# A change to a kernel

A Trainium2 kernel in raw Bass for eight cores. Each change is traced through the code before it is run; then its result is given, and at the end why.

## The inputs

From the reference program:

~~~python
D_MODEL = 1024
BATCH = 16
SEQ = 2048
DEPTH = 1
CHUNK = 64
CONV_CH = D_MODEL
CONV_WIDTH = 31
RET_HEADS = 4
RET_DK = D_MODEL // RET_HEADS
RET_DV = 2 * RET_DK
RET_QK = RET_HEADS * RET_DK
RET_V = RET_HEADS * RET_DV
FFN_HIDDEN = 2816
FFN_CONV_WIDTH = 3
PLE_DIM = 256
ROPE_BASE = 10000.0
LN_EPS = 1e-5
DEEPNORM_ALPHA = (2.0 * DEPTH) ** 0.25
DEEPNORM_BETA = (8.0 * DEPTH) ** -0.25
SPLIT_IDX = (
    CONV_CH,
    2 * CONV_CH,
    2 * CONV_CH + RET_QK,
    2 * CONV_CH + 2 * RET_QK,
    2 * CONV_CH + 2 * RET_QK + RET_V,
    2 * CONV_CH + 2 * RET_QK + 2 * RET_V,
    2 * CONV_CH + 2 * RET_QK + 2 * RET_V + D_MODEL,
)
IN_COLS = 2 * CONV_CH + 2 * RET_QK + 2 * RET_V + 2 * D_MODEL
def setup_inputs(seed: int = 0) -> dict:
    key = jax.random.key(seed)
    ks = jax.random.split(key, 32)
    f32 = jnp.float32
    L = DEPTH
    x = jax.random.normal(ks[0], (BATCH, SEQ, D_MODEL), f32)
    offsets = jax.random.randint(ks[1], (BATCH, 1), 0, 64) * CHUNK
    positions = (offsets + jnp.arange(SEQ, dtype=jnp.int32)[None, :]).astype(jnp.int32)
    p = jax.random.normal(ks[2], (DEPTH, BATCH, SEQ, PLE_DIM), f32)
    beta = DEEPNORM_BETA
    def gain(k, shape):
        return 1.0 + 0.05 * jax.random.normal(k, shape, f32)
    def small(k, shape):
        return 0.02 * jax.random.normal(k, shape, f32)
    return {
        'x': x,
        'positions': positions,
        'p': p,
        'ln0_g': gain(ks[3], (D_MODEL,)),
        'ln0_b': small(ks[4], (D_MODEL,)),
        'w_in': jax.random.normal(ks[5], (L, D_MODEL, IN_COLS), f32) * D_MODEL ** -0.5,
        'b_gate': small(ks[6], (L, 2, D_MODEL)),
        'conv_dw_w': jax.random.normal(ks[7], (L, CONV_WIDTH, CONV_CH), f32) * CONV_WIDTH ** -0.5,
        'conv_dw_b': small(ks[8], (L, CONV_CH)),
        'conv_ln_g': gain(ks[9], (L, CONV_CH)),
        'conv_ln_b': small(ks[10], (L, CONV_CH)),
        'w_conv_o': _xavier(ks[11], (L, CONV_CH, D_MODEL), beta),
        'b_conv_o': small(ks[12], (L, D_MODEL)),
        'ret_gn_g': gain(ks[13], (L, RET_HEADS, RET_DV)),
        'w_ret_o': _xavier(ks[14], (L, RET_V, D_MODEL), beta),
        'w_out': _xavier(ks[15], (L, D_MODEL, D_MODEL), beta),
        'ln1_g': gain(ks[16], (L, D_MODEL)),
        'ln1_b': small(ks[17], (L, D_MODEL)),
        'w_ffn_up': _xavier(ks[18], (L, D_MODEL, 2 * FFN_HIDDEN), beta),
        'ffn_dw_w': jax.random.normal(ks[19], (L, FFN_CONV_WIDTH, 2 * FFN_HIDDEN), f32) * FFN_CONV_WIDTH ** -0.5,
        'ffn_dw_b': small(ks[20], (L, 2 * FFN_HIDDEN)),
        'w_ffn_down': _xavier(ks[21], (L, FFN_HIDDEN, D_MODEL), beta),
        'w_ple': _xavier(ks[22], (L, PLE_DIM, D_MODEL), beta),
        'w_ple_gate': jax.random.normal(ks[23], (L, D_MODEL, D_MODEL), f32) * D_MODEL ** -0.5,
        'b_ple_gate': small(ks[24], (L, D_MODEL)),
        'ln2_g': gain(ks[25], (L, D_MODEL)),
        'ln2_b': small(ks[26], (L, D_MODEL)),
    }
~~~

## The kernel

This version passes the check below. Parts that the changes do not touch are left out, as marked.

~~~python
import contextlib
import numpy as np
import concourse.bass as bass
import concourse.mybir as mybir
from concourse.bass_utils import run_bass_kernel_spmd
F32 = mybir.dt.float32
BF16 = mybir.dt.bfloat16
I32 = mybir.dt.int32
AF = mybir.ActivationFunctionType
ALU = mybir.AluOpType
NCORES = 8
D = 1024
SEQ = 2048
TB = 512
NBLK = 8
TOK = 4096
H = 4
NJ = 22
EPS = 1e-5
ALPHA = 2.0 ** 0.25
# ... lines 21 to 38 left out
WALL = _wall()
WIDX = {k: i for i, k in enumerate(WALL)}
NW = len(WALL)
# ... lines 42 to 46 left out
    for i, key in enumerate(WALL):
# ... lines 48 to 116 left out
    P = np.zeros((128, NP), np.float32)
# ... lines 118 to 140 left out
class Ring:
# ... lines 142 to 147 left out
    def take(self, key):
        assert key not in self.at, key
        self.at[key] = (self.count % self.n, self.count // self.n)
        self.count += 1
    def slot(self, key):
        return self.at[key][0]
    def full(self, key):
        s, turn = self.at[key]
        return self.fulls[s], turn + 1
    def freed(self, key):
        s, turn = self.at[key]
        return self.frees[s], turn + 1
# ... lines 160 to 164 left out
    def full_sem(self, key):
        return self.fulls[self.at[key][0]]
    def free_sem(self, key):
        return self.frees[self.at[key][0]]
def build_nc(nblk=NBLK):
# ... lines 170 to 182 left out
    out_d = nc.dram_tensor("out", [TOK, D], F32, kind="ExternalOutput").ap()
    ROWV = {"g0": 0, "b0": 1, "g1": 2, "b1": 3, "g2": 4, "b2": 5, "bpg": 6}
    with contextlib.ExitStack() as st:
# ... lines 186 to 189 left out
        def sem(name):
            return st.enter_context(nc.semaphore(name))
# ... lines 192 to 198 left out
        GV = sb("GV", [128, D], F32)
        BV = sb("BV", [128, D], F32)
# ... lines 201 to 203 left out
        XFS = sb("XFS", [128, 10240], BF16)
        UM = sb("UM", [128, 8 * 544], BF16)
        UH = sb("UH", [128, 8, 30], BF16)
        CS = sb("CS", [128, 2, TB], F32)
        RET = sb("RET", [128, 23296], BF16)
        Y32 = sb("Y32", [128, 8, TB], F32)
        FR = sb("FR", [128, 8, TB], F32)
        BA = sb("BA", [128, 8, TB], BF16)
        T = sb("T", [128, 4, D], F32)
# ... lines 213 to 219 left out
        XB = XFS[:, 0:4096].rearrange("p (t c) -> p t c", t=4)
        FC = XFS[:, 4096:8192].bitcast(F32).rearrange("p (s t) -> p s t", s=4)
        SBF = XFS[:, 8192:10240].rearrange("p (s d e) -> p s d e", s=2, d=2)
        U = UM[:].rearrange("p (f t) -> p f t", f=8)
# ... lines 224 to 233 left out
        HID = RET[:, 0:NJ * TB].rearrange("p (j t) -> p j t", j=NJ)
        URA = RET[:, 11264:11264 + 8640].rearrange("p (s g t) -> p s g t", s=4, g=4)
        URB = XFS[:, 0:8640].rearrange("p (s g t) -> p s g t", s=4, g=4)
# ... lines 237 to 244 stand in the diff
            "r0": RET[:, 0:4096].bitcast(F32), "r1": RET[:, 4096:8192].bitcast(F32),
            "ra": RET[:, 11264:15360].bitcast(F32), "rb": RET[:, 15360:19456].bitcast(F32),
# ... lines 247 to 260 stand in the diff
        ZH = ZHT[:, :].rearrange("p (c t) -> p c t", c=44)
        COS = CS[:, 0, :]
        SIN = CS[:, 1, :]
        def pc(name, f=None, n=1):
            o, w = PCOLS[name]
            if f is None:
                return PAR[:, o:o + w]
            return PAR[:, o + f:o + f + n]
        def lnc(kind, tt, c, n=1):
            o = 128 + kind * 64 + tt * 16 + c
            return SMALL[:, o:o + n]
# ... lines 272 to 274 left out
        P = Ring(nc, st, "ps", 8)
        def bank(key):
            return PS[P.slot(key)]
        def bankb(key):
            return PS[P.slot(key)][:].bitcast(BF16)
        c_par, c_mk, c_id = sem("par_here"), sem("mask_here"), sem("ident_here")
        ones_made, cw_made, cw_kept = sem("ones_made"), sem("conv_weights_made"), sem("conv_weights_kept")
        negh_made, id4_made = sem("negh_made"), sem("id4_made")
# ... lines 283 to 289 stand in the diff
        x_here = [sem("x_here%d" % i) for i in range(4)]
        h_gone = [sem("h_gone%d" % i) for i in range(4)]
        r_here = [sem("res_here%d" % i) for i in range(4)]
        o_gone = [sem("o_gone%d" % i) for i in range(4)]
        pos_here, p_here = sem("pos_here"), sem("p_here")
        gv_here, bv_here = sem("gv_here"), sem("bv_here")
        l_var = [sem("ln%d_var" % i) for i in range(3)]
        l_rs = [sem("ln%d_rstd" % i) for i in range(3)]
# ... lines 298 to 308 stand in the diff
        ta_made, tp_made, tb_made, mix_made = sem("ga_tanh"), sem("ga_plus"), sem("gb_tanh"), sem("mix_made")
        f_corr, f_acc, f_conv, f_silu, f_hid = sem("ffn_halo"), sem("ffn_acc"), sem("ffn_conv"), sem("ffn_silu"), sem("ffn_hid")
        g_tanh, t_add = sem("pgate_tanh"), sem("ple_add")
# ... lines 312 to 317 stand in the diff
        for b in range(nblk):
            if b > 0 and b + 1 < nblk:
                GSEQ.append(("g0", b + 1))
                BSEQ.append(("b0", b + 1))
            GSEQ += [("g1", b), ("bpg", b), ("g2", b)]
            BSEQ += [("b1", b), ("b2", b)]
        def gv_at(name, b):
            return gv_here, 16 * (GSEQ.index((name, b)) + 1)
        def bv_at(name, b):
            return bv_here, 16 * (BSEQ.index((name, b)) + 1)
# ... lines 328 to 345 left out
        def cast_done(k):
            n = sum(1 for j in range(k + 1) if by_dve(j) == by_dve(k))
            return (dve_cast if by_dve(k) else act_cast), n
# ... lines 349 to 357 left out
        def _(pe):
            def take(key):
                P.take(key)
                if P.turn(key):
                    pe.wait_ge(*P.before(key))
                return PS[P.slot(key)]
            def chunk(b, name, kt, last):
                n = len(wq)
                s = n % NSLOT
                wq.append((b, name))
                wlast.append(last)
                wslot.append(s)
                wprev.append(owner.get(s))
                owner[s] = n
                k = len(staged)
                if k < len(JOBS) and WALL[JOBS[k][1]] == name and JOBS[k][0] == (k >= NW) and (k < NW or b == 1):
                    wturn.append(None)
                    staged.append(n)
                    pe.wait_ge(*cast_done(k))
                else:
                    loads[s] += 1
                    wturn.append(loads[s])
                    pe.wait_ge(w_full[s], 16 * loads[s])
                return WR[:, s, :].rearrange("p (k c) -> p k c", k=kt)
# ... lines 382 to 385 left out
            def pair(b, name, i, X, keys):
                W = chunk(b, (name, i), 8, keys[1])
                for q in range(2):
                    bk = take(keys[q])
# ... lines 390 to 399 left out
            def h1t(b, tt):
# ... lines 401 to 425 left out
            def conv(b):
                for f in range(8):
                    key = ("dw", b, f)
                    if b == 0:
                        pe.wait_ge(cw_made, f // 2 + 1)
                        W = CWB[:, 64 * (f // 2):64 * (f // 2) + 64, :]
# ... lines 432 to 438 stand in the diff
                            ins = pe.matmul(bk[32 * g:32 * g + 32, :], lhsT=W[:, (f % 2) * 32 + g * 8 + kq, :],
                                            rhs=UR[f // 4][:, f % 4, g, 4 * kq:4 * kq + 512], start=kq == 0, stop=kq == 7)
                    ins.then_inc(P.full_sem(key), 1)
# ... lines 442 to 448 stand in the diff
                        ins = pe.matmul(bk[:], lhsT=ONB[:], rhs=X[:, f, :], start=f == 0, stop=f == 7)
                    ins.then_inc(P.full_sem(key), 1)
            def head_qk(b, h, which):
                keys = [("qk", b, h, which, d) for d in range(2)]
                pair(b, "qk"[which], h, BB, keys)
            def head_vg(b, h, part):
                W = [chunk(b, ("vg"[part], h, kq), 4, ("vg", b, h, part, 3)) for kq in range(2)]
                for tt in range(4):
# ... lines 457 to 459 left out
                    bk = take(key)
# ... lines 461 to 464 left out
            def scores(b, h):
# ... lines 466 to 474 left out
                for c in range(2):
                    key = ("sc", b, h, c)
                    bk = take(key)
# ... lines 478 to 482 left out
                    ins.then_inc(P.full_sem(key), 1)
            def sums(b, h, c):
                n = 4 * b + h
# ... lines 486 to 492 stand in the diff
                        ins = pe.matmul(bk[:], lhsT=KZ[:, 2 * c + jt, d * 128:(d + 1) * 128], rhs=VV[:, 2 * c + jt, :],
                                        start=jt == 0, stop=jt == 1)
                    ins.then_inc(P.full_sem(key), 1)
                pe.wait_ge(*P.freed(("sc", b, h, c)))
                inter = c == 1 or not first(b)
                if c == 1:
                    pe.wait_ge(sb1_made, 2 * n + 2)
                elif inter:
                    pe.wait_ge(sb0_made, 2 * (4 * nonfirst(b) + h) + 2)
                for it in range(2):
                    tt = 2 * c + it
                    key = ("y", b, h, tt)
                    bk = take(key)
# ... lines 506 to 526 left out
            def gate_co(b, mp):
                Wg = chunk(b, ("ga", mp), 8, ("ga", b, 2 * mp + 1))
                Wc = chunk(b, ("co", mp), 8, ("co", b, 2 * mp + 1))
                for q in range(2):
                    m = 2 * mp + q
                    cols = slice(q * 128, (q + 1) * 128)
                    bk = take(("ga", b, m))
# ... lines 534 to 536 left out
                    bk = take(("co", b, m))
# ... lines 538 to 544 left out
            for b in range(nblk):
# ... lines 546 to 575 left out
                for m in range(8):
                    key = ("ro", b, m)
                    W = chunk(b, ("ro", m), 16, key)
                    bk = take(key)
# ... lines 580 to 584 left out
                W = {}
                for tt in range(4):
                    for half in range(2):
# ... lines 588 to 593 left out
                        bk = take(key)
# ... lines 595 to 605 left out
                for jp in range(11):
                    Wu = [chunk(b, (("ug", "uv")[part], jp), 8, ("up", b, jp * 2 + 1, part)) for part in range(2)]
                    for q in range(2):
                        for part in range(2):
                            key = ("up", b, jp * 2 + q, part)
                            bk = take(key)
# ... lines 612 to 623 left out
                for half in range(2):
                    W = [chunk(b, ("pg", half, kq), 4, ("pg", b, half, 3)) for kq in range(2)]
                    for tt in range(4):
                        tok = slice(tt * 128, (tt + 1) * 128)
                        key = ("pg", b, half, tt)
                        bk = take(key)
# ... lines 630 to 632 left out
                        if half == 0 and tt == 0:
                            pe.wait_ge(*P.freed(("pt", b)))
                        key = ("pp", b, half, tt)
                        bk = take(key)
                        for k in range(2):
                            ins = pe.matmul(bk[:], lhsT=PT[:, k, tok], rhs=Wp[:, k, half * 512:(half + 1) * 512], start=k == 0, stop=k == 1)
                        ins.then_inc(P.full_sem(key), 1)
                    if half == 0 and b + 1 < nblk:
# ... lines 641 to 646 stand in the diff
                        W = chunk(b, ("dn", half, c), 4, used)
                        if c == 0:
                            bks = [take(k) for k in keys]
                        pe.wait_ge(f_hid, NJ * b + 4 * c + nj)
                        for tt in range(4):
# ... lines 652 to 654 left out
                            if c == 5:
                                ins.then_inc(P.full_sem(keys[tt]), 1)
                            elif tt == 3:
                                ins.then_inc(dn_used, 1)
# ... lines 659 to 667 stand in the diff
                return
            last = wlast[p]
            if last[0] is dn_used:
                eng.wait_ge(*last)
            else:
                eng.wait_ge(*P.full(last))
# ... lines 674 to 676 left out
        def _(act):
            def cast(b, i):
                if (b, i) not in JOBS:
                    return
                k = JOBS.index((b, i))
                assert not by_dve(k)
                act.wait_ge(*stage_full(k))
                slot_free(act, staged[k])
                act.activation(out=WR[:, wslot[staged[k]], :], in_=stage_of(k), func=AF.Copy).then_inc(act_cast, 1)
            def normalise(kind, b, tt):
                act.wait_ge(l_rs[kind], 4 * b + tt + 1)
                act.activation(out=T[:, tt, :], in_=T[:, tt, :], func=AF.Identity, bias=lnc(kind, tt, 15),
                               scale=lnc(kind, tt, 14)).then_inc(l_norm[kind], 1)
# ... lines 690 to 699 left out
            def conv_gate(b, f):
                key = ("cg", b, f)
                act.wait_ge(*P.full(key))
                if f >= 4:
                    act.wait_ge(*P.freed(("cv", b, f - 4)))
                elif b > 0 and f == 2:
                    act.wait_ge(mix_made, 8 * b)
                act.activation(out=FC[:, f % 4, :], in_=bank(key)[:], func=AF.Tanh, scale=0.5).then_inc(P.free_sem(key), 1)
            def conv_out(b, f):
                key = ("dw", b, f)
                act.wait_ge(*P.full(key))
# ... lines 711 to 721 stand in the diff
                act.activation(out=ST[:, 0, :], in_=bank(key)[:], func=AF.Copy)
                act.activation(out=ST[:, 1, :], in_=bank(key)[:], func=AF.Square).then_inc(P.free_sem(key), 1)
            def conv_silu(b):
                act.preload_act_table_set("sqrt_and_others")
                act.wait_ge(*P.freed(("e", b)))
                act.activation(out=ST[:, 1, :], in_=ST[:, 1, :], func=AF.Sqrt, bias=pc("eps", 0)).then_inc(ln_sd, 1)
# ... lines 728 to 782 left out
            def kz_out(b, h):
# ... lines 784 to 788 left out
                act.activation(out=kz[:, 1, :, :], in_=kb[:, 1, :, :], func=AF.Copy, scale=pc("zs", 2 * h + 1)).then_inc(P.free_sem(key), 1)
            def ga_tanh(b, m):
                key = ("ga", b, m)
                act.wait_ge(*P.full(key))
                if m >= 4:
# ... lines 794 to 804 stand in the diff
                xt_out(0, tt)
            cast(0, 3)
            cast(0, 4)
            cast(0, 5)
            for f in range(8):
                conv_gate(0, f)
                if f % 2 == 1:
                    cast(0, 5 + f)
                    cast(0, 6 + f)
            rope(0)
            act.wait_ge(c_par, 16)
# ... lines 816 to 824 stand in the diff
                for h in range(H + 1):
                    if h >= 1:
# ... lines 827 to 867 left out
                    if h in (2, 3) and b + 1 < nblk:
                        normalise(0, b + 1, 2 * (h - 2))
                        normalise(0, b + 1, 2 * (h - 2) + 1)
                if b == 0:
                    act.wait_ge(*cast_done(44))
                for m in range(8):
# ... lines 874 to 885 stand in the diff
                    normalise(1, b, 0)
                    normalise(1, b, 1)
                    normalise(1, b, 2)
# ... lines 889 to 944 left out
                for i in range(8):
# ... lines 946 to 949 left out
                    if i == 3:
                        cast(b, 83)
                    if i == 7:
                        for k in range(84, 89):
                            cast(b, k)
# ... lines 955 to 962 stand in the diff
            def step(ins):
                ins.then_inc(v_step, 1)
                done[0] += 1
            def settle():
                dve.wait_ge(v_step, done[0])
            def tt2(out, in0, in1, op):
                return dve.tensor_tensor(out=out, in0=in0, in1=in1, op=op)
            def stt(out, in0, scalar, in1, op0, op1):
                return dve.scalar_tensor_tensor(out=out, in0=in0, scalar=scalar, in1=in1, op0=op0, op1=op1)
            def stats(kind, b, tt):
# ... lines 973 to 975 left out
                dve.bn_aggr(out=lnc(kind, tt, 12, 2), in_=lnc(kind, tt, 0, 12)).then_inc(l_var[kind], 1)
            def x_stats(b, tt):
                if b == 0:
                    dve.wait_ge(x0_here[tt], 16)
# ... lines 980 to 992 stand in the diff
            def u_halo(b):
                dve.memset(U[:, :, 542:544], 0.0)
                if first(b):
                    dve.memset(U[:, :, 0:30], 0.0).then_inc(halo_u, 1)
                else:
                    settle()
                    dve.tensor_copy(out=U[:, :, 0:30], in_=UH[:]).then_inc(halo_u, 1)
# ... lines 1000 to 1004 left out
            def u_keep(b):
                if b + 1 < nblk and not first(b + 1):
                    dve.wait_ge(*P.freed(("cv", b, 7)))
                    step(dve.tensor_copy(out=UH[:], in_=U[:, :, 512:542]))
            def cast(i):
                assert by_dve(i)
                dve.wait_ge(*stage_full(i))
                slot_free(dve, staged[i])
# ... lines 1013 to 1022 stand in the diff
                dve.wait_ge(*P.freed(km))
                tt2(ST[:, 1, :], bank(ke)[:], ST[:, 1, :], ALU.subtract).then_inc(P.free_sem(ke), 1)
# ... lines 1025 to 1062 left out
            def rotate(b, h, which):
# ... lines 1064 to 1073 left out
                tt2(FC[:, 2, :], bank(kb)[:], COS, ALU.mult).then_inc(P.free_sem(kb), 1)
                tt2(FC[:, 3, :], bank(ka)[:], SIN, ALU.mult).then_inc(P.free_sem(ka), 1)
            def masks(b, h):
                for c in range(2):
                    key = ("sc", b, h, c)
                    dve.wait_ge(*P.full(key))
                    tt2(SD[:, c, 0:256], bank(key)[:, 0:256], MK[:, h, :], ALU.mult)
# ... lines 1081 to 1092 stand in the diff
                        dve.wait_ge(sb1_made, 2 * n + d + 1)
                    else:
                        dve.wait_ge(sb0_made, 2 * (4 * nonfirst(b) + h) + d + 1)
                    stt(SF[:, h, d, :], SF[:, h, d, :], GC[h], bank(key)[:], ALU.mult, ALU.add).then_inc(P.free_sem(key), 1)
# ... lines 1097 to 1121 left out
            def wo_out(b, tt):
                dve.wait_ge(r_here[tt], 16 * (b + 1))
                for half in range(2):
                    key = ("wo", b, tt, half)
                    dve.wait_ge(*P.full(key))
                    hs = slice(half * 512, half * 512 + 512)
# ... lines 1128 to 1137 left out
            def dn_out(b, half):
                hs = slice(half * 512, half * 512 + 512)
                for tt in range(4):
                    key = ("dn", b, half, tt)
                    dve.wait_ge(*P.full(key))
                    dve.wait_ge(t_add, 8 * b + 4 * half + tt + 1)
                    stt(T[:, tt, hs], bank(key)[:], float(1.0 / ALPHA), T[:, tt, hs], ALU.mult, ALU.add).then_inc(P.free_sem(key), 1)
            def out_stats(b, tt):
                dve.wait_ge(*P.freed(("dn", b, 0, tt)))
# ... lines 1147 to 1154 stand in the diff
            step(dve.tensor_scalar(out=pc("cdw"), in0=pc("cdw"), scalar1=0.5, scalar2=None, op0=ALU.mult))
            step(tt2(ID4[:], IDB[:, 0:32], IDB[:, 32:64], ALU.add))
            settle()
# ... lines 1158 to 1167 stand in the diff
            u_keep(0)
            rope_arg(0)
            for f in range(8):
# ... lines 1171 to 1174 left out
            for b in range(nblk):
# ... lines 1176 to 1269 left out
                for j in range(NJ):
                    A = A2[:, j % 4, :, :]
                    keys = [("up", b, j, part) for part in range(2)]
# ... lines 1273 to 1288 left out
                def bias(i):
                    half, tt = i // 4, i % 4
# ... lines 1291 to 1297 left out
                def ple(i):
                    half, tt = i // 4, i % 4
                    key = ("pp", b, half, tt)
                    hs = slice(half * 512, half * 512 + 512)
# ... lines 1302 to 1307 left out
                for i in range(8):
# ... lines 1309 to 1311 left out
                    if i == 4 and b + 1 < nblk:
                        conv_var(b + 1)
                ple(7)
                if b + 1 < nblk:
# ... lines 1316 to 1332 stand in the diff
            def step(ins):
                ins.then_inc(p_step, 1)
                done[0] += 1
            def settle():
                pool.wait_ge(p_step, done[0])
            def tt2(out, in0, in1, op):
                return pool.tensor_tensor(out=out, in0=in0, in1=in1, op=op)
# ... lines 1340 to 1372 left out
            def load_g(name):
                i = ROWV[name]
                pool.dma_start(out=GV[:], in_=gb_d[i:i + 1, :].partition_broadcast(128)).then_inc(gv_here, 16)
            def load_b(name):
                i = ROWV[name]
                pool.dma_start(out=BV[:], in_=gb_d[i:i + 1, :].partition_broadcast(128)).then_inc(bv_here, 16)
            def rows(b, tt):
                r0 = b * TB + tt * 128
                return slice(r0, r0 + 128)
            def h_make(b, tt):
                pool.wait_ge(l_norm[0], 4 * b + tt + 1)
                pool.wait_ge(*gv_at("g0", g0_of(b)))
                pool.wait_ge(*bv_at("b0", g0_of(b)))
                step(tt2(T[:, tt, :], T[:, tt, :], GV[:], ALU.mult))
                settle()
                tt2(T[:, tt, :], T[:, tt, :], BV[:], ALU.add).then_inc(h_made, 1)
                h_store(b, tt)
            def h_store(b, tt):
                pool.wait_ge(*h_at(b, tt))
                pool.dma_start(out=hs_d[rows(b, tt), :], in_=T[:, tt, :]).then_inc(h_gone[tt], 16)
            def out_make(b, tt):
# ... lines 1394 to 1398 left out
                tt2(T[:, tt, :], T[:, tt, :], BV[:], ALU.add).then_inc(o_made, 1)
                out_store(b, tt)
            def out_store(b, tt):
                pool.wait_ge(o_made, 4 * b + tt + 1)
                pool.dma_start(out=out_d[rows(b, tt), :], in_=T[:, tt, :]).then_inc(o_gone[tt], 16)
            def x_load(b, tt):
# ... lines 1405 to 1411 stand in the diff
            def ga_plus(b, m):
                pool.wait_ge(*P.freed(("ga", b, m)))
                pool.tensor_scalar(out=FC[:, m % 4, :], in0=FC[:, m % 4, :], scalar1=1.0, scalar2=1.0, op0=ALU.add,
                                   op1=ALU.mult).then_inc(tp_made, 1)
            def h1_add(b, tt):
                pool.wait_ge(xb1_made, 4 * b + tt + 1)
                tt2(T[:, tt, :], T[:, tt, :], BV[:], ALU.add).then_inc(h1_made, 1)
            pool.dma_start(out=IDB[:], in_=id_d).then_inc(c_id, 16)
            pool.memset(NEGH[:], -0.5).then_inc(negh_made, 1)
            load_g("g0")
            load_b("b0")
# ... lines 1423 to 1438 stand in the diff
                    if h < H:
                        rotated(b, h, 0)
                    else:
# ... lines 1442 to 1480 left out
                    if h == 3 and nxt:
                        rstd(0, b + 1, 2)
                        rstd(0, b + 1, 3)
                        h_make(b + 1, 0)
                        h_make(b + 1, 1)
                    if h == 4 and nxt:
# ... lines 1487 to 1493 stand in the diff
                rstd(1, b, 1)
                rstd(1, b, 2)
                h1_add(b, 0)
# ... lines 1497 to 1503 left out
                pool.dma_start(out=PL, in_=p_d[b * TB:(b + 1) * TB, :].rearrange("(t p) c -> p t c", p=128)).then_inc(p_here, 16)
                for j in range(NJ):
                    pool.wait_ge(f_silu, NJ * b + j + 1)
                    tt2(HID[:, j, :], A2[:, j % 4, 0, :], A2[:, j % 4, 1, :], ALU.mult).then_inc(f_hid, 1)
                pool.wait_ge(*P.freed(("pg", b, 1, 3)))
                load_g("g2")
# ... lines 1510 to 1530 stand in the diff
                sp.dma_start(out=UR[half][32 * tap:32 * tap + 32, :, g, :],
                             in_=U[32 * g:32 * g + 32, 4 * half:4 * half + 4, tap:tap + 540]).then_inc(ur_here[half], 16)
            def stage_load(k):
                again, i = JOBS[k]
                p = stage_user(k)
# ... lines 1536 to 1559 stand in the diff
                if not written_back(k):
                    return
                s = wslot[staged[k]]
                sp.wait_ge(*cast_done(k))
                sp.dma_start(out=wb_d[JOBS[k][1]], in_=WR[:, s, :]).then_inc(w_kept[s], 16)
            def residual(b):
                for tt in range(4):
# ... lines 1567 to 1572 left out
                    r0 = b * TB + tt * 128
                    sp.dma_start(out=T[:, tt, :], in_=hs_d[r0:r0 + 128, :]).then_inc(r_here[tt], 16)
            def pos_load(b):
                if b > 0:
                    sp.wait_ge(r_arg, 2 * b)
                sp.dma_start(out=POSI[:], in_=pos_d[:, b * TB:(b + 1) * TB].partition_broadcast(128)).then_inc(pos_here, 16)
# ... lines 1579 to 1584 stand in the diff
            sp.dma_start(out=MK[:].rearrange("p h i -> p (h i)"), in_=mk_d).then_inc(c_mk, 16)
            back = 0
# ... lines 1587 to 1594 left out
            for n, (b, name) in enumerate(wq):
# ... lines 1596 to 1604 left out
                if wturn[n] is None:
# ... lines 1606 to 1610 left out
                    cast_seen = max(cast_seen, i - 6, -1 if p is None else p)
                    while back <= cast_seen:
# ... lines 1613 to 1623 stand in the diff
                    continue
                if n < staged[NW - 1]:
                    ahead = sum(1 for k in staged if k < n) + (2 if name[0] in ("cg", "cv") else 1)
# ... lines 1627 to 1635 left out
                else:
                    i = WIDX[name]
                    src = wb_d[i]
                    if (b, name) in first_read:
# ... lines 1640 to 1645 stand in the diff
    inp = {k: np.asarray(v) for k, v in inp.items()}
    P, mk = _pack_params(inp)
# ... lines 1648 to 1675 left out
~~~

## The check

Each version is built for the chip and then run in the instruction-level simulator with its race detector on. The run must end, and the outputs must be finite and agree with the reference within bounds. A version can fail by a data race, a semaphore race, a deadlock, NaN or inf, wrong values, a read of memory that it has not written, or a refusal by the build. The simulator fills memory that was never written with NaN and refuses most reads of bytes that still belong to an earlier tile.

## Change 1, to the kernel above

~~~diff
--- before.py
+++ after.py
@@ -237,8 +237,9 @@
         UR = [URA, URB]
         A2 = FR[:].rearrange("p (s a) t -> p s a t", s=4)
         FRB = FR[:].rearrange("p a t -> p (a t)").bitcast(BF16)
-        YB = FRB[:, 0:4096].rearrange("p (f t) -> p f t", f=8)
-        SQ = FRB[:, 4096:8192].rearrange("p (f t) -> p f t", f=8)
+        TH = T[:].rearrange("p t c -> p (t c)").bitcast(BF16)
+        YBS = [FRB[:, 0:4096].rearrange("p (f t) -> p f t", f=8), TH[:, 0:4096].rearrange("p (f t) -> p f t", f=8)]
+        SQS = [FRB[:, 4096:8192].rearrange("p (f t) -> p f t", f=8), TH[:, 4096:8192].rearrange("p (f t) -> p f t", f=8)]
         REGION = {
             "t0": T[:, 0:2, :].rearrange("p t c -> p (t c)"), "t1": T[:, 2:4, :].rearrange("p t c -> p (t c)"),
             "s": SF[:, 2:4, :, :].rearrange("p h d e -> p (h d e)"),
@@ -247,14 +248,13 @@
             "f0": FR[:, 0:4, :].rearrange("p a t -> p (a t)"), "f1": FR[:, 4:8, :].rearrange("p a t -> p (a t)"),
             "y0": Y32[:, 0:4, :].rearrange("p a t -> p (a t)"), "y1": Y32[:, 4:8, :].rearrange("p a t -> p (a t)"),
             "u": UM[:, 0:4096].bitcast(F32), "x": XFS[:, 0:4096].bitcast(F32)}
-        STAGE = ("s y0 y1 r0 r1 ra rb s y0 y1 r0 r1 s y0 t0 t1 r0 r1 s f0 f1 r1 y0 y1 f0 f1 s r1 y0 y1 f0 f1 "
+        STAGE = ("s y0 y1 r0 r1 ra rb s y0 y1 r0 r1 s y0 f0 f1 r0 r1 s t0 t1 r1 y0 y1 f0 f1 s r1 y0 y1 f0 f1 "
                  "y0 y1 f0 f1 u f0 f1 u f0 f1 u f0 f1 u ra rb u ra rb ra rb ra rb ra "
                  "rb ra y0 y1 y0 y1 y0 y1 y0 y1 y0 y1 y0 y1 y0 y1 y0 y1 y0 y1 y0 y1 "
                  "y0 y1 u ra rb x u ra rb x u ra rb x u ra rb").split()
         assert len(STAGE) == NW
-        LATER = list(range(14, 36)) + list(range(46, 52)) + list(range(84, 95))
-        JOBS = [(0, i) for i in range(NW)] + [(1, i) for i in LATER]
-        STAGE += ["f0 f1 y0 y1".split()[k % 4] for k in range(22)] + ["ra", "rb"] * 3 + ["u ra rb x".split()[k % 4] for k in range(11)]
+        LATER = []
+        JOBS = [(0, i) for i in range(NW)]
         assert len(STAGE) == len(JOBS)
         CWB = FRB.rearrange("p (n c) -> p n c", c=32)
         PL = ST[:, 0, :].bitcast(BF16).rearrange("p (t c) -> p t c", t=4)
@@ -283,7 +283,6 @@
         st_here = {r: sem("stage_here_" + r) for r in REGION}
         act_cast, dve_cast = sem("act_cast"), sem("dve_cast")
         w_kept = [sem("w_kept%d" % i) for i in range(NSLOT)]
-        h0_made = sem("h0_made")
         w_full = [sem("w_full%d" % i) for i in range(NSLOT)]
         dn_used = sem("dn_used")
         x0_here = [sem("x0_here%d" % i) for i in range(4)]
@@ -298,11 +297,13 @@
         l_norm = [sem("ln%d_norm" % i) for i in range(3)]
         h_made, xb_made, xb1_made, h1_made, o_made = sem("h_made"), sem("xb_made"), sem("xb1_made"), sem("h1_made"), sem("o_made")
         b1_mul = sem("ln1_scaled")
+        e_made, e_gone = sem("end_made"), sem("end_gone")
         r_arg, r_cs = sem("rope_arg"), sem("rope_cs")
         rot_m, qk_made = sem("rot_mul"), sem("qk_made")
         sb0_made, sb1_made = sem("state_start_bf"), sem("state_mid_bf")
         y_var, y_rs, rb_made = sem("y_var"), sem("y_rstd"), sem("rb_made")
         cg_made, halo_u = sem("cg_tanh"), sem("halo_u")
+        ur0_here = [sem("ur0_here%d" % i) for i in range(2)]
         ur_here = [sem("ur_here%d" % i) for i in range(2)]
         c_y, yb_made = sem("conv_y"), sem("conv_yb")
         ln_sd, ln_rs, c_norm, c_silu = sem("cln_sd"), sem("cln_rs"), sem("conv_norm"), sem("conv_silu")
@@ -312,6 +313,8 @@
         v_step, p_step = sem("dve_step"), sem("pool_step")
         def first(b):
             return b % 4 == 0
+        def last(b):
+            return b % 4 == 3
         def nonfirst(b):
             return sum(1 for i in range(b) if not first(i))
         GSEQ, BSEQ = [("g0", 0)], [("b0", 0)]
@@ -432,7 +435,10 @@
                     elif f % 2 == 0:
                         W = chunk(b, ("cw", f // 2), 64, ("dw", b, f + 1))
                     if f % 4 == 0:
-                        pe.wait_ge(ur_here[f // 4], 256 * (b + 1))
+                        if b == 0:
+                            pe.wait_ge(ur0_here[f // 4], 256)
+                        else:
+                            pe.wait_ge(ur_here[f // 4], 256 * b)
                     bk = take(key)
                     for kq in range(8):
                         for g in range(4):
@@ -442,7 +448,7 @@
             def conv_stats(b):
                 pe.wait_ge(yb_made, 8 * (b + 1))
                 pe.wait_ge(*P.freed(("dw", b, 7)))
-                for kind, X in (("m", YB), ("e", SQ)):
+                for kind, X in (("m", YBS[b == 0]), ("e", SQS[b == 0])):
                     key = (kind, b)
                     bk = take(key)
                     for f in range(8):
@@ -486,7 +492,7 @@
                 if c == 0:
                     pe.wait_ge(*P.freed(("kt", b, h)))
                     pe.wait_ge(*P.freed(("vg", b, h, 0, 3)))
-                for d in range(2):
+                for d in range(0 if c == 1 and last(b) else 2):
                     key = ("pk", b, h, c, d)
                     bk = take(key)
                     for jt in range(2):
@@ -641,6 +647,20 @@
                         conv_stats(b + 1)
                 for half in range(2):
                     keys = [("dn", b, half, tt) for tt in range(4)]
+                    if half == 1 and b == nblk - 1:
+                        W = {}
+                        for tt in range(4):
+                            for c in range(6):
+                                if tt == 0:
+                                    W[c] = chunk(b, ("dn", half, c), 4, keys[3])
+                                    pe.wait_ge(f_hid, NJ * (b + 1))
+                                if c == 0:
+                                    bk = take(keys[tt])
+                                for k in range(4 if c < 5 else 2):
+                                    j = 4 * c + k
+                                    ins = pe.matmul(bk[:], lhsT=HID[:, j, tt * 128:(tt + 1) * 128], rhs=W[c][:, k, :], start=j == 0, stop=j == NJ - 1)
+                            ins.then_inc(P.full_sem(keys[tt]), 1)
+                        break
                     for c in range(6):
                         nj = 4 if c < 5 else 2
                         used = (dn_used, 10 * b + 5 * half + c + 1) if c < 5 else keys[3]
@@ -659,9 +679,7 @@
         def angle(b, i):
             return FC[:, i, :] if b else ST[:, i, :]
         def h_at(b, tt):
-            if b == 0 and tt < 2:
-                return h0_made, tt + 1
-            return h_made, 4 * b + tt - 1
+            return h_made, 4 * b + tt + 1
         def slot_free(eng, n):
             p = wprev[n]
             if p is None:
@@ -711,11 +729,10 @@
                 if b > 0 and f == 0:
                     act.wait_ge(f_hid, NJ * b)
                 act.activation(out=Y32[:, f, :], in_=bank(key)[:], func=AF.Identity, bias=pc("cdb", f)).then_inc(c_y, 1)
-                if b > 0:
-                    conv_square(b, f)
-            def conv_square(b, f):
-                key = ("dw", b, f)
-                act.activation(out=SQ[:, f, :], in_=bank(key)[:], func=AF.Square, bias=pc("cdb", f)).then_inc(P.free_sem(key), 1)
+                if b == 0 and f == 0:
+                    for tt in range(4):
+                        act.wait_ge(h_gone[tt], 16)
+                act.activation(out=SQS[b == 0][:, f, :], in_=bank(key)[:], func=AF.Square, bias=pc("cdb", f)).then_inc(P.free_sem(key), 1)
             def conv_mean(b):
                 key = ("m", b)
                 act.wait_ge(*P.full(key))
@@ -794,11 +811,7 @@
                     act.wait_ge(*P.freed(("co", b, m - 4)))
                 act.activation(out=FC[:, m % 4, :], in_=bank(key)[:], func=AF.Tanh, scale=0.5, bias=BGH[:, m:m + 1]).then_inc(P.free_sem(key), 1)
             act.preload_act_table_set("silu_and_others")
-            normalise(0, 0, 0)
-            normalise(0, 0, 1)
             cast(0, 0)
-            normalise(0, 0, 2)
-            normalise(0, 0, 3)
             cast(0, 1)
             cast(0, 2)
             for tt in range(4):
@@ -816,9 +829,6 @@
             act.wait_ge(*cast_done(13))
             for f in range(8):
                 conv_out(0, f)
-            act.wait_ge(cw_kept, 16)
-            for f in range(8):
-                conv_square(0, f)
             conv_mean(0)
             conv_silu(0)
             for b in range(nblk):
@@ -874,12 +884,10 @@
                     key = ("gb", b, m)
                     act.wait_ge(*P.full(key))
                     act.activation(out=FR[:, m, :], in_=bank(key)[:], func=AF.Tanh, scale=0.5, bias=BGH[:, 8 + m:9 + m]).then_inc(P.free_sem(key), 1)
-                    if m % 2 == 1:
-                        cast(b, 46 + m // 2)
                 if b + 1 < nblk:
                     for tt in range(4):
                         xt_out(b + 1, tt)
-                    for i in range(50, 56):
+                    for i in range(46, 56):
                         cast(b, i)
                     conv_gate(b + 1, 0)
                     conv_gate(b + 1, 1)
@@ -955,8 +963,6 @@
                 if b + 1 < nblk:
                     conv_silu(b + 1)
                     rope(b + 1)
-            for tt in range(4):
-                normalise(2, nblk - 1, tt)
         @block.vector
         def _(dve):
             done = [0]
@@ -980,13 +986,15 @@
                 else:
                     dve.wait_ge(x_here[tt], 16 * b)
                 stats(0, b, tt)
-            def h0_make(tt):
-                dve.wait_ge(l_norm[0], tt + 1)
+            def x0_gain(tt):
                 dve.wait_ge(*gv_at("g0", 0))
+                dve.wait_ge(l_var[0], tt + 1)
+                step(stt(T[:, tt, :], T[:, tt, :], lnc(0, tt, 12), GV[:], ALU.subtract, ALU.mult))
+            def x0_cast(tt):
+                settle()
                 dve.wait_ge(*bv_at("b0", 0))
-                step(tt2(T[:, tt, :], T[:, tt, :], GV[:], ALU.mult))
-                settle()
-                tt2(T[:, tt, :], T[:, tt, :], BV[:], ALU.add).then_inc(h0_made, 1)
+                dve.wait_ge(l_rs[0], tt + 1)
+                stt(XB[:, tt, :], T[:, tt, :], lnc(0, tt, 14), BV[:], ALU.mult, ALU.add).then_inc(xb_made, 1)
             def x_cast(b, tt):
                 dve.wait_ge(*h_at(b, tt))
                 dve.tensor_copy(out=XB[:, tt, :], in_=T[:, tt, :]).then_inc(xb_made, 1)
@@ -1013,10 +1021,10 @@
                 dve.tensor_copy(out=WR[:, wslot[staged[i]], :], in_=stage_of(i)).then_inc(dve_cast, 1)
             def conv_yb(b, f):
                 if b == 0 and f == 0:
-                    dve.wait_ge(*P.full(("dw", 0, 7)))
-                    dve.wait_ge(cw_kept, 16)
+                    for tt in range(4):
+                        dve.wait_ge(h_gone[tt], 16)
                 dve.wait_ge(c_y, 8 * b + f + 1)
-                dve.tensor_copy(out=YB[:, f, :], in_=Y32[:, f, :]).then_inc(yb_made, 1)
+                dve.tensor_copy(out=YBS[b == 0][:, f, :], in_=Y32[:, f, :]).then_inc(yb_made, 1)
             def conv_var(b):
                 ke, km = ("e", b), ("m", b)
                 dve.wait_ge(*P.full(ke))
@@ -1081,12 +1089,12 @@
                     stt(SD[:, c, 256:384], bank(key)[:, 256:384], G128[h], MK[:, h, 0:128], ALU.mult, ALU.mult).then_inc(P.free_sem(key), 1)
             def state(b, h, c):
                 n = 4 * b + h
-                for d in range(2):
+                for d in range(0 if c == 1 and last(b) else 2):
                     key = ("pk", b, h, c, d)
                     dve.wait_ge(*P.full(key))
                     if c == 0 and first(b):
                         if b > 0:
-                            dve.wait_ge(*P.freed(("pk", b - 1, h, 1, d)))
+                            dve.wait_ge(sb1_made, 2 * (n - 4) + d + 1)
                         dve.tensor_copy(out=SF[:, h, d, :], in_=bank(key)[:]).then_inc(P.free_sem(key), 1)
                         continue
                     if c == 1:
@@ -1147,8 +1155,6 @@
                 dve.wait_ge(*P.freed(("dn", b, 1, tt)))
                 stats(2, b, tt)
             dve.memset(ONB[:], 1.0 / 1024).then_inc(ones_made, 1)
-            for tt in range(4):
-                x_stats(0, tt)
             dve.wait_ge(c_par, 16)
             dve.wait_ge(c_id, 16)
             dve.tensor_scalar(out=BGH[:], in0=pc("bg"), scalar1=0.5, scalar2=None, op0=ALU.mult)
@@ -1158,10 +1164,18 @@
             step(tt2(ID4[:], ID4[:], IDB[:, 64:96], ALU.add))
             settle()
             tt2(ID4[:], ID4[:], IDB[:, 96:128], ALU.add).then_inc(id4_made, 1)
-            h0_make(0)
-            h0_make(1)
-            for tt in range(4):
-                x_cast(0, tt)
+            x_stats(0, 0)
+            x_stats(0, 1)
+            x0_gain(0)
+            x_stats(0, 2)
+            x0_cast(0)
+            x0_gain(1)
+            x_stats(0, 3)
+            x0_cast(1)
+            x0_gain(2)
+            x0_gain(3)
+            x0_cast(2)
+            x0_cast(3)
             u_halo(0)
             for f in range(8):
                 conv_val(0, f)
@@ -1316,17 +1330,30 @@
                     conv_norm(b + 1)
                     rope_arg(b + 1)
                 dn_out(b, 0)
-                dn_out(b, 1)
+                if b + 1 < nblk:
+                    dn_out(b, 1)
+            b = nblk - 1
             for tt in range(4):
-                out_stats(nblk - 1, tt)
+                dve.wait_ge(*P.freed(("dn", b, 0, tt)))
+                step(dve.bn_stats(out=lnc(2, tt, 0, 6), in_=T[:, tt, 0:512]))
+            dve.wait_ge(*gv_at("g2", b))
+            dve.wait_ge(*bv_at("b2", b))
             for tt in range(4):
-                b = nblk - 1
-                dve.wait_ge(l_norm[2], 4 * b + tt + 1)
-                dve.wait_ge(*gv_at("g2", b))
-                dve.wait_ge(*bv_at("b2", b))
-                step(tt2(T[:, tt, :], T[:, tt, :], GV[:], ALU.mult))
+                key = ("dn", b, 1, tt)
+                dve.wait_ge(*P.full(key))
+                dve.wait_ge(t_add, 8 * b + 4 + tt + 1)
+                stt(T[:, tt, 512:1024], bank(key)[:], float(1.0 / ALPHA), T[:, tt, 512:1024], ALU.mult, ALU.add).then_inc(P.free_sem(key), 1)
+                dve.wait_ge(*P.freed(key))
+                step(dve.bn_stats(out=lnc(2, tt, 6, 6), in_=T[:, tt, 512:1024]))
                 settle()
-                tt2(T[:, tt, :], T[:, tt, :], BV[:], ALU.add).then_inc(o_made, 1)
+                dve.bn_aggr(out=lnc(2, tt, 12, 2), in_=lnc(2, tt, 0, 12)).then_inc(l_var[2], 1)
+                dve.wait_ge(l_var[2], 4 * b + tt + 1)
+                step(stt(T[:, tt, :], T[:, tt, :], lnc(2, tt, 12), GV[:], ALU.subtract, ALU.mult))
+                settle()
+                dve.wait_ge(l_rs[2], 4 * b + tt + 1)
+                for half in range(2):
+                    hs = slice(half * 512, half * 512 + 512)
+                    stt(T[:, tt, hs], T[:, tt, hs], lnc(2, tt, 14), BV[:, hs], ALU.mult, ALU.add).then_inc(e_made, 1)
         @block.gpsimd
         def _(pool):
             done = [0]
@@ -1405,7 +1432,7 @@
                 if b == 1:
                     pool.wait_ge(h_gone[tt], 16)
                     pool.wait_ge(xb_made, tt + 1)
-                    pool.wait_ge(*cast_done(14 + tt // 2))
+                    pool.wait_ge(*cast_done(19 + tt // 2))
                 else:
                     pool.wait_ge(o_gone[tt], 16 * (b - 1))
                 pool.dma_start(out=T[:, tt, :], in_=x_d[rows(b, tt), :]).then_inc(x_here[tt], 16)
@@ -1423,16 +1450,26 @@
             pool.wait_ge(negh_made, 1)
             for tt in range(4):
                 rstd(0, 0, tt)
-            for tt in range(2, 4):
-                h_make(0, tt)
             pool.wait_ge(c_par, 16)
             pool.wait_ge(id4_made, 1)
             for q in range(4):
                 n = slice(64 * q, 64 * q + 64)
                 tt2(CWB[:, n, :], ID4[:].unsqueeze(1).broadcast_to([128, 64, 32]),
                     pc("cdw", 64 * q, 64).unsqueeze(2).broadcast_to([128, 64, 32]), ALU.mult).then_inc(cw_made, 1)
-            for tt in range(2):
+            for tt in range(4):
+                pool.wait_ge(xb_made, tt + 1)
+                step(pool.tensor_scalar(out=T[:, tt, :], in0=T[:, tt, :], scalar1=lnc(0, tt, 14), scalar2=1.0, op0=ALU.mult, op1=ALU.mult))
+                settle()
+                tt2(T[:, tt, :], T[:, tt, :], BV[:], ALU.add).then_inc(h_made, 1)
                 h_store(0, tt)
+            pool.wait_ge(halo_u, 1)
+            pool.wait_ge(*cast_done(6))
+            for k in range(32):
+                if k % 16 == 0:
+                    pool.wait_ge(*P.freed(("cv", 0, 3 + 4 * (k // 16))))
+                half, g, tap = k // 16, k // 4 % 4, k % 4
+                pool.dma_start(out=UR[half][32 * tap:32 * tap + 32, :, g, :],
+                               in_=U[32 * g:32 * g + 32, 4 * half:4 * half + 4, tap:tap + 540]).then_inc(ur0_here[half], 16)
             for b in range(nblk):
                 nxt = b + 1 < nblk
                 for h in range(H + 1):
@@ -1487,7 +1524,7 @@
                         h_make(b + 1, 2)
                         h_make(b + 1, 3)
                 if nxt:
-                    pool.wait_ge(h_made, 4 * (b + 2) - 2)
+                    pool.wait_ge(h_made, 4 * (b + 2))
                 load_g("g1")
                 load_b("b1")
                 rstd(1, b, 0)
@@ -1510,21 +1547,16 @@
             for tt in range(4):
                 rstd(2, nblk - 1, tt)
             for tt in range(4):
-                out_store(nblk - 1, tt)
-            for tt in range(4):
-                pool.wait_ge(o_gone[tt], 16 * nblk)
+                pool.wait_ge(o_gone[tt], 16 * (nblk - 1))
         @block.sync
         def _(sp):
             def shift_copy(b, i):
                 if i == 0:
                     sp.wait_ge(halo_u, b + 1)
-                    if b == 0:
-                        sp.wait_ge(*cast_done(6))
                     if b == 1:
                         sp.wait_ge(*cast_done(57))
                         sp.wait_ge(*cast_done(56))
-                    if b > 0:
-                        sp.wait_ge(*P.full(("h1t", b - 1, 3)))
+                    sp.wait_ge(*P.full(("h1t", b - 1, 3)))
                 if i % 16 == 0:
                     sp.wait_ge(*P.freed(("cv", b, 3 + 4 * (i // 16))))
                 half, g, tap = i // 16, i // 4 % 4, i % 4
@@ -1536,24 +1568,27 @@
                 if p is not None:
                     sp.wait_ge(*cast_done(p))
                 if k in (14, 15):
-                    for tt in range(2 * (k - 14), 2 * (k - 14) + 2):
-                        sp.wait_ge(h_gone[tt], 16)
-                    sp.wait_ge(xb_made, 4)
-                if (again and i in (14, 15)) or k in (19, 20):
                     sp.wait_ge(cw_kept, 16)
-                    sp.wait_ge(*P.full(("e", again)))
-                if (again and i in (16, 17)) or k in (22, 23):
-                    sp.wait_ge(c_silu, 8 * (again + 1))
+                    sp.wait_ge(*P.full(("dw", 0, 7)))
+                if k in (19, 20):
+                    sp.wait_ge(*P.full(("e", 0)))
+                if k == NW:
+                    sp.wait_ge(*P.full(("e", 1)))
+                    sp.wait_ge(c_silu, 16)
+                if k in (22, 23):
+                    sp.wait_ge(c_silu, 8)
                 if k == 36:
                     sp.wait_ge(*P.full(("dw", 0, 7)))
-                if i in (46, 47):
+                if k in (46, 47) or (again and 44 <= i < 56):
                     sp.wait_ge(*P.freed(("rt", again, 3, 1)))
                 if k in (58, 59):
                     sp.wait_ge(mix_made, 8)
-                if k == 80 or (again and i == 84):
+                if again and 79 <= i < 80:
+                    sp.wait_ge(*P.freed(("wo", 1, 3, 1)))
+                if k == 80 or (again and i > 80):
                     for half in range(2):
-                        sp.wait_ge(ur_here[half], 256 * (again + 2))
-                if k in (81, 82, 83) or (again and i in (85, 86, 87)):
+                        sp.wait_ge(ur_here[half], 256 * (again + 1))
+                if k in (81, 82, 83) or (again and i > 80):
                     sp.wait_ge(*P.full(("dw", again + 1, 7)))
                 sp.dma_start(out=stage_of(k), in_=wf_d[i]).then_inc(st_here[STAGE[k]], 16)
             def write_back(k):
@@ -1579,6 +1614,8 @@
             sp.dma_start(out=PAR[:], in_=par_d).then_inc(c_par, 16)
             for tt in range(4):
                 sp.dma_start(out=T[:, tt, :], in_=x_d[tt * 128:(tt + 1) * 128, :]).then_inc(x0_here[tt], 16)
+            for tt in range(4):
+                sp.wait_ge(x0_here[tt], 16)
             for i in range(7):
                 stage_load(i)
             pos_load(0)
@@ -1613,11 +1650,6 @@
                         write_back(back)
                         back += 1
                     if i == 9:
-                        for k in range(16):
-                            shift_copy(0, k)
-                    if i == 11:
-                        for k in range(16, 32):
-                            shift_copy(0, k)
                         for q in range(4):
                             sp.wait_ge(cw_made, q + 1)
                         sp.dma_start(out=cw_d.rearrange("n p c -> p n c"), in_=FRB.rearrange("p (n c) -> p n c", n=4)).then_inc(cw_kept, 16)
@@ -1640,6 +1672,13 @@
                         sp.wait_ge(*kept(kept_by(i)))
                 sz = 1024 if name[0] == "dn" and name[2] == 5 else 2048
                 sp.dma_start(out=WR[:, s, 0:sz], in_=src[:, 0:sz]).then_inc(w_full[s], 16)
+            for tt in range(4):
+                for half in range(2):
+                    r0 = (nblk - 1) * TB + tt * 128
+                    hs = slice(half * 512, half * 512 + 512)
+                    sp.wait_ge(e_made, 2 * tt + half + 1)
+                    sp.dma_start(out=out_d[r0:r0 + 128, hs], in_=T[:, tt, hs]).then_inc(e_gone, 16)
+            sp.wait_ge(e_gone, 128)
     return nc
 _CACHE = {}
 def kernel(**inp):
~~~

### Trace

1. Hunks in order.
 - YBS/SQS: block 0's YB and SQ move to bf16 views of T (TH 0:4096 and 4096:8192).
 - STAGE swaps t0/t1 with f0/f1. LATER empties, so JOBS has NW entries.
 - `h0_made` goes. `e_made`, `e_gone`, `ur0_here` and `last(b)` arrive.
 - PE waits on `ur0_here` for block 0 and `ur_here` 256*b after it. It skips pk for c == 1 in last blocks and reorders the final dn half.
 - `h_at` becomes `h_made, 4*b+tt+1`.
 - ACT: conv_square is merged into conv_out, the four `normalise(0, 0, tt)` go, casts 46–55 are regrouped, and the final `normalise(2, ...)` goes.
 - DVE: x0_gain/x0_cast replace h0_make and x_cast; the state wait and the tail change.
 - Pool: makes h for block 0 from T after `xb_made`, does the block 0 shift copies, and loses the last out_store.
 - SP: new stage waits, shift copies removed for block 0, new half-row stores at the end.

2. T as YB/SQ in block 0. `TH[:, 0:4096]` is 8192 bytes, which is T rows tt 0 and 1; SQ covers tt 2 and 3. Could a write meet the h store? ACT before its first square and DVE before its first copy both wait `h_gone[tt], 16` for all four tt, and a DMA's full 16 means its data has landed. Readers are the PE stats matmuls. Jobs 19 and 20 (counting STAGE: 18 "s", 19 "t0", 20 "t1") wait `P.full(("e", 0))`, which follows the "m" group on PE, where the Trainium skill has matmuls complete in program order. x_load(1) waits `cast_done(19 + tt // 2)`. Closed.

3. f0/f1 at jobs 14 and 15 overlay CWB. The waits are `cw_kept, 16` and `P.full(("dw", 0, 7))`. The cw store sits at i == 9, before these loads on SP, so SP does not wait for its own later work. Closed as far as the printed lines go; the load position within the loop is left out.

4. Block 0 normalisation on DVE. x0_gain waits `l_var[0], tt + 1` and `gv_here`, writes (x − mean)·g under `step`. x0_cast calls settle, waits `bv_here` and `l_rs[0]`, and writes XB with rstd and b. For tt 0: stats, gain, settle, cast. For tt 2 and 3: both gains, then settle inside x0_cast(2) covers both. Pool's rstd loop needs only l_var and negh_made before it, so x0_cast gets its rstd. All SBUF operands start at partition 0.

5. Pool's block 0 h. It waits `xb_made, tt + 1`, so XB has been read out of T; multiplies by rstd, settles, adds BV, increments h_made, and stores. h_made reaches 4 after block 0, matching `h_at(0, 3)` = 4. BV's landing is carried by DVE's bv wait before xb_made. Closed.

6. Block 0 shift copies. Pool waits halo_u, cast_done(6) and `freed(("cv", 0, 3))` or 7. URA spans RET 11264–19904, under stages ra (job 5) and rb (job 6). Is job 5 covered? ACT itself issues cast(0, 5) and cast(0, 6) in that order, and its assert says neither is DVE's, so the act_cast count for job 6 covers both. Sixteen copies per half give 256, as `ur0_here[..], 256` asks; later blocks start at 256*1. Counts agree.

7. Removed code: which increments leave with `normalise(0, 0, 0..3)`? Each one did `.then_inc(l_norm[kind], 1)` with kind 0. Their old consumers were h0_make (counts 1, 2) and h_make(0, 2..3) (counts 3, 4), both gone. The later consumer is h_make, which no hunk touches; hunk offsets agree (+27 after the DVE tail and +27 at x_load), so nothing between them changed:
`pool.wait_ge(l_norm[0], 4 * b + tt + 1)`.
For h_make(1, 0) that is l_norm[0] ≥ 5.

8. Count the remaining increments. In block 0, ACT runs `normalise(0, b + 1, 2 * (h - 2))` and its pair at h = 2 and h = 3: tt 0, 1, 2, 3 of block 1, four increments in all. l_norm[0] therefore stands at 4 when Pool reaches `if h == 3 and nxt: ... h_make(b + 1, 0)`. In the old code it stood at 8. Does normalise itself stall? It waits `l_rs[0], 4*1+tt+1`; the block 0 rstd calls are kept, so that count is still right. The shift is in l_norm alone.

9. Can a fifth increment arrive anyway? The next ones are `normalise(0, 2, 0)` in ACT's block 1 loop. Before that, ACT's block 0 end has `xt_out(b + 1, tt)`, the transposes of block 1's XB, which x_cast(1, tt) fills only after `h_at(1, tt)` = h_made 5..8. h_made comes from the stalled Pool. Independently, normalise(0, 2, ·) needs rstd, which Pool issues after the stall. The cycle is closed: Pool waits for ACT, which waits through PE and DVE for Pool. No left-out line was altered to add an increment, and the printed old counts matched exactly without one.

10. Remaining places. The state wait `sb1_made, 2 * (n - 4) + d + 1` names block b−1's conversion of the same head, replacing a pk key that no longer exists. The tail's e_made counts 2*tt+half+1 match eight increments, and e_gone 128 = 8·16. `l_norm[2]` loses only final increments whose consumers went too. None of that tail is reached.

11. Weighing: the stall at h_make(1, 0), needing 5 with 4 available, occurs on every schedule, in block 0's fourth head step. No earlier race was found in the printed start-up. Forecast: the simulator stops with Pool, and behind it DVE, PE and ACT, waiting for ever.

Verdict before the run: it deadlocks (chance of passing: 4 in 100).

### Result

The version deadlocked.

~~~text
DeadlockException: Deadlock detected!
simulate(): machine quiescent with 5 timeline(s) still parked — deadlock:
  Core 0: ACT waits for DVE, DVE waits for PL, PL waits for ACT.
  Core 0: ACT is stuck at I-20211 (EventSemaphore, just before kernel.py:772): ps_free4 (Sem112) is 15 and must be >= 16. DVE I-25045 (TensorCopy, kernel.py:1098) would add 1, but comes 6 instructions after I-25039, where DVE is stuck; 225 more instructions would add to it.
  Core 0: DVE is stuck at I-25039 (EventSemaphore, just before kernel.py:977): ga_plus (Sem215) is 0 and must be >= 1. PL I-31944 (TensorScalarPtr, kernel.py:1441) would add 1, but comes 17 instructions after I-31927, where PL is stuck; 63 more instructions would add to it.
  Core 0: PL is stuck at I-31927 (EventSemaphore, just before kernel.py:1366): ln0_norm (Sem182) is 4 and must be >= 5. ACT I-20906 (Activation, kernel.py:706) would add 1, but comes 695 instructions after I-20211, where ACT is stuck; 23 more instructions would add to it.
  Core 0: PE is stuck at I-1280 (EventSemaphore, just before kernel.py:387): ps_free1 (Sem109) is 15 and must be >= 16. ACT I-20272 (Activation, kernel.py:798) would add 1, but comes 61 instructions after I-20211, where ACT is stuck; 225 more instructions would add to it.
  Core 0: SP is stuck at I-34461 (EventSemaphore, just before kernel.py:1593): act_cast (Sem137) is 39 and must be >= 40. ACT I-20224 (Activation, kernel.py:703) would add 1, but comes 13 instructions after I-20211, where ACT is stuck; 44 more instructions would add to it.
~~~

## Trying a fix

Steps 7 to 9 found it: PL's `ln0_norm` at 4, needing 5, is `h_make(1, 0)` asking `4 * b + tt + 1` of `l_norm[0]` after block 0's four `normalise` calls went. ACT, DVE, PE and SP queue behind it. The wait must count from block 1.

~~~diff
--- before.py
+++ after.py
@@ -1408,5 +1408,5 @@
                 return slice(r0, r0 + 128)
             def h_make(b, tt):
-                pool.wait_ge(l_norm[0], 4 * b + tt + 1)
+                pool.wait_ge(l_norm[0], 4 * (b - 1) + tt + 1)
                 pool.wait_ge(*gv_at("g0", g0_of(b)))
                 pool.wait_ge(*bv_at("b0", g0_of(b)))
~~~

Every remaining `h_make` call names block 1 or later, so its wait runs from 1 to 28, and ACT's `normalise(0, b + 1, ...)` calls give exactly 28 increments in that order. The wait still covers the tile that Pool reads. No space or other count changes. The risk is a fault that the stall hid: the casts 46 to 49 now follow `xt_out(b + 1, tt)`, and the new stage waits and the tail have not run. The printed lines show none, so a pass is likely. Chance of passing: 80 in 100.

The patched version passed the check.

The run confirms the repair of the `h_make` wait, for the simulator only; the patched version was not run on a chip. The patch cures the fault and gives up neither an overlap nor a part of the change. The forecast's "the new stage waits and the tail have not run" is too wide: with `act_cast` at 39, the waits for jobs 14, 15, 19, 20, 22 and 23 had been passed. No other place needs mending in the printed lines.

## Why change 1 failed

A wait's absolute target must match the increments left before it. The rule comes from the code: `4 * b + tt + 1` held only while ACT's `normalise(0, 0, tt)` supplied four counts for block 0, although Pool's later calls never read that block's tiles. A chip would hang as well: the Trainium skill on debugging hangs names unsatisfiable semaphore waits as a cause (not run).

The trace in hindsight. The forecast was right, and by the real cause: steps 7 and 8 decided it.

Step 9 names another cycle than the one in the message: "Pool waits for ACT, which waits through PE and DVE for Pool". The message gives ACT waits for DVE, DVE waits for PL, PL waits for ACT. PE is not in the cycle, and ACT parks at I-20211, 695 instructions before its next increment of `l_norm[0]`. DVE is held by `ga_plus` at 0, not by `h_made`. The dependence that step 9 names, from `xt_out(b + 1, tt)` through `x_cast(1, tt)` to `h_made`, is in the code, but ACT and DVE stop before they reach it.

Step 11's list of stalled engines omits SP, which is parked too.

Step 3 rested on left-out SP lines. The doubts of steps 2 to 6 and 10 are settled by the patched version, which changes only the `h_make` wait, for the simulator alone.

To carry over. When a block's work moves to another engine and its increments disappear, recount every remaining wait on that semaphore that uses an absolute target such as `4 * b + tt + 1`, including waits in functions that the diff does not touch.
